# A change to a kernel

A Trainium2 kernel in Tile. Each change is traced through the code before it is run; then its result is given, and at the end why.

## The inputs

From the reference program:

~~~python
D_MODEL = 1024
BATCH = 1
SEQ = 512
DEPTH = 1
CHUNK = 64
D_CONV = 1024
CONV_WIDTH = 3
HEAD_DIM = 64
N_HEADS = 16
D_ATT = N_HEADS * HEAD_DIM
Q_BLOCK = 128
N_GROUPS = 4
EXPERTS_PER_GROUP = 8
N_EXPERTS = N_GROUPS * EXPERTS_PER_GROUP
TOP_K = 2
D_EXPERT = 512
MOE_BLOCK = 256
EPS = 1e-6
SPLITS = (D_CONV, D_CONV, D_CONV, D_ATT, D_ATT, D_ATT, N_HEADS, D_MODEL, D_MODEL)
D_IN_PROJ = sum(SPLITS)
kernel_name = "hybrid_conv_fox_hiermoe_block"
_drawn_inputs = setup_inputs
def setup_inputs(seed: int = 0) -> dict:
    key = jax.random.key(seed)
    ks = jax.random.split(key, 20)
    f32 = jnp.float32
    nrm = lambda k, shape, fan: jax.random.normal(k, shape, f32) * (fan ** -0.5)
    return {
        "x": jax.random.normal(ks[0], (BATCH, SEQ, D_MODEL), f32),
        "norm_mix_g": 1.0 + 0.02 * jax.random.normal(ks[1], (D_MODEL,), f32),
        "w_in": nrm(ks[2], (D_MODEL, D_IN_PROJ), D_MODEL),
        "conv_w": nrm(ks[3], (CONV_WIDTH, D_CONV), CONV_WIDTH),
        "conv_b": 0.01 * jax.random.normal(ks[4], (D_CONV,), f32),
        "b_forget": jax.random.uniform(ks[5], (N_HEADS,), f32, 1.0, 6.0),
        "w_conv_out": nrm(ks[6], (D_CONV, D_MODEL), D_CONV),
        "w_att_out": nrm(ks[7], (D_ATT, D_MODEL), D_ATT),
        "w_out": nrm(ks[8], (D_MODEL, D_MODEL), D_MODEL),
        "norm_ffn_g": 1.0 + 0.02 * jax.random.normal(ks[9], (D_MODEL,), f32),
        "w_router_group": nrm(ks[10], (D_MODEL, N_GROUPS), D_MODEL),
        "w_router_expert": nrm(ks[11], (N_GROUPS, D_MODEL, EXPERTS_PER_GROUP), D_MODEL),
        "w_e_gate": nrm(ks[12], (N_EXPERTS, D_MODEL, D_EXPERT), D_MODEL),
        "w_e_up": nrm(ks[13], (N_EXPERTS, D_MODEL, D_EXPERT), D_MODEL),
        "w_e_down": nrm(ks[14], (N_EXPERTS, D_EXPERT, D_MODEL), D_EXPERT),
        "norm_final_g": 1.0 + 0.02 * jax.random.normal(ks[15], (D_MODEL,), f32),
    }
def setup_inputs(seed=0):
    import zlib
    import numpy as np
    out = dict(_drawn_inputs(seed))
    spreads = {}
    factors = {'conv_b': 4.929, 'norm_final_g': 2.864}
    for name, (base, spread) in spreads.items():
        noise = np.random.default_rng([zlib.crc32(name.encode()), seed]).standard_normal(out[name].shape)
        drawn = base * np.exp(spread * noise) if base else spread * noise
        out[name] = __import__('jax').numpy.asarray(drawn.astype(out[name].dtype))
    for name, factor in factors.items():
        out[name] = (out[name] * factor).astype(out[name].dtype)
    return out
~~~

## The kernel

This version passes the check below. Parts that the changes do not touch are left out, as marked.

~~~python
import math
from contextlib import ExitStack
from itertools import islice
import numpy as np
import concourse.bass as bass
import concourse.bacc as _bacc
import concourse.tile as _tile
from concourse import bass_utils, mybir
from concourse.masks import make_identity
from concourse._compat import with_exitstack
F32 = mybir.dt.float32
F32R = mybir.dt.float32r
BF = mybir.dt.bfloat16
I32 = mybir.dt.int32
U32 = mybir.dt.uint32
AF = mybir.ActivationFunctionType
ALU = mybir.AluOpType
AX = mybir.AxisListType
PSUM = bass.MemoryType.PSUM
DRAM = bass.MemoryType.DRAM
P = 128
T = 512
D = 1024
NK = D // P
NTB = T // P
NH = 16
DH = 64
EPS = 1e-6
CW = 256
NEG = -1e30
BIG = 1 << 16
NB_B = 6
NHALF, XHALF = 5, 1
GRP = 3
GROUPS = [2] + [3] * 10
ORDER = [p + 16 * j for p in range(16) for j in range(2)]
COL_B, COL_C, COL_U = 0, 1024, 2048
COL_Q, COL_K, COL_V = 3072, 4096, 5120
COL_F, COL_GC, COL_GA = 6144, 6160, 7184
@with_exitstack
def block_kernel(ctx, tc, x, norm_mix_g, w_in, conv_w, conv_b, b_forget, w_conv_out,
                 w_att_out, w_out, norm_ffn_g, w_router_group, w_router_expert,
                 w_e_gate, w_e_up, w_e_down, norm_final_g, out, dbg=None):
    nc = tc.nc
    x = x[0]
    out = out[0]
    const = ctx.enter_context(tc.tile_pool(name="const", bufs=1))
    dram = ctx.enter_context(tc.tile_pool(name="dram", bufs=1, space=DRAM))
    identf = const.tile([P, P], F32, name="identf")
    make_identity(nc, identf)
    identb = const.tile([P, P], BF, name="identb")
    nc.vector.tensor_copy(identb, identf)
    maskb = const.tile([P, P], BF, name="maskb")
    nc.gpsimd.memset(maskb, 0.0)
    nc.gpsimd.affine_select(out=maskb, in_=maskb, pattern=[[-1, P]], compare_op=ALU.is_ge,
                            fill=NEG, base=0, channel_multiplier=1)
    eps_t = const.tile([P, 1], F32, name="eps_t")
    nc.vector.memset(eps_t, EPS)
    wrm = const.tile([P, P], BF, name="wrm")
    nc.vector.memset(wrm, 0.0)
    def warm(ps, n, rhs=None):
        if rhs is None:
            ps, rhs = ps.rearrange("p (a b) -> p a b", b=P), wrm.unsqueeze(1).to_broadcast([P, T // P, P])
        for _ in range(n):
            nc.tensor.matmul(ps, wrm, rhs, start=True, stop=True)
    wraw = ctx.enter_context(tc.tile_pool(name="wraw", bufs=2))
    whl = ctx.enter_context(tc.tile_pool(name="whl", bufs=NHALF))
    ph1 = ExitStack()
    hpool = ph1.enter_context(tc.tile_pool(name="hpool", bufs=1))
    psp = ph1.enter_context(tc.tile_pool(name="psp", bufs=2, space=PSUM))
    def split(src, hi, lo, eng=nc.vector):
        nc.scalar.activation(hi, src, AF.Copy)
        eng.tensor_sub(lo, src, hi.bitcast(F32))
    HK = NK // 2
    def half(name, pool=whl):
        return (pool.tile([P, HK * CW], F32R, tag="whi", name=f"whi_{name}"),
                pool.tile([P, HK * CW], F32R, tag="wlo", name=f"wlo_{name}"))
    def load_w(src, name):
        return split_w(load_raw(src, name), name)
    def load_raw(src, name):
        raw = wraw.tile([P, NK, CW], F32, tag="wraw", name=f"raw_{name}")
        nc.sync.dma_start(raw, src.rearrange("(k p) f -> p k f", p=P))
        return raw
    def split_w(raw, name):
        res = ([], [])
        for i in range(2):
            hl = [t.rearrange("p (k f) -> p k f", k=HK) for t in half(f"{name}_{i}")]
            split(raw[:, i * HK:(i + 1) * HK], hl[0], hl[1])
            for r, t in zip(res, hl):
                r.append(t)
        return res
    def blk(t, k, sl):
        return t[k // HK][:, k % HK, sl] if isinstance(t, list) else t[:, k, sl]
    def mm3(ps, lhs, rhs, lsl, rsl, mid=None):
        i = 0
        for k in range(NK):
            if k == HK and mid:
                mid()
            for a, b in ((0, 0), (0, 1), (1, 0)):
                nc.tensor.matmul(ps, blk(lhs[a], k, lsl), blk(rhs[b], k, rsl),
                                 start=i == 0, stop=i == 3 * NK - 1)
                i += 1
    hT = (hpool.tile([P, NK, T], F32R, name="hT_hi"), hpool.tile([P, NK, T], F32R, name="hT_lo"))
    def rsqrt_steps(pairs, pool):
        cs = []
        for i, (dst, ss) in enumerate(pairs):
            v, vh, y, t = (pool.tile([P, ss.shape[1]], F32, tag=f"rs_{c}{i}", name=f"rs_{c}{i}") for c in "vhyt")
# ... lines 108 to 129 left out
    def rsqrt(pairs, pool):
        for _ in rsqrt_steps(pairs, pool):
            pass
    attx = ExitStack()
    att = attx.enter_context(tc.tile_pool(name="att", bufs=2, side="right"))
    ps_s = attx.enter_context(tc.tile_pool(name="ps_s", bufs=2, space=PSUM))
    ps_t = attx.enter_context(tc.tile_pool(name="ps_t", bufs=2, space=PSUM))
    ps_o = attx.enter_context(tc.tile_pool(name="ps_o", bufs=2, space=PSUM))
    def pt_tile(a, i):
        return att.tile([P, 1408], F32R, tag=f"PT{a}{i}", name=f"PT{a}{i}", bufs=1)
    def p_tile(name):
        return att.tile([P, 1280], F32, tag="P", name=name)
    vv = {}
    def v_tiles(g):
        for j in range(2):
            vv[2 * g + j] = att.tile([P, NTB, 2, 2, DH], F32R, tag="v", name=f"v{2 * g + j}", bufs=3)
    def v_out(g, t0, ps):
        n = ps.shape[1]
        for j in range(2):
            hi, lo = (vv[2 * g + j][:, t0:t0 + n, :, a] for a in range(2))
            pj = ps[:, :, j * P:(j + 1) * P].rearrange("p t (r d) -> p t r d", r=2)
            nc.scalar.activation(hi, pj, AF.Copy)
            nc.vector.tensor_sub(lo, pj, hi.bitcast(F32))
    qk = {}
    def qk_mm(nm, pair, w, early=False):
        ps = (ps_o if early else psp).tile([P, T], F32, tag="o" if early else "proj", name=f"ps{nm}{pair}")
        j = pair % 2
        mm3(ps, w, hT, slice(j * P, (j + 1) * P), slice(0, T))
        return ps
    def qk_out(nm, pair, ps):
        if nm == "q":
            sc = 1.0 / math.sqrt(DH)
            qs = att.tile([P, 2, T], F32R, tag="q", name=f"q{pair}", bufs=3)
        else:
            kh = att.tile([P, 2, T], F32R, tag="khi", name=f"khi{pair}", bufs=3)
            kl = att.tile([P, T], F32R, tag="klo", name=f"klo{pair}", bufs=3)
# ... lines 166 to 176 left out
    def proj_qk(g):
        for nm, c0 in (("q", COL_Q), ("k", COL_K)):
            w = load_w(w_in[:, c0 + g * CW:c0 + (g + 1) * CW], f"{nm}{g}")
            for pair in (2 * g, 2 * g + 1):
                qk_out(nm, pair, qk_mm(nm, pair, w))
                yield
    NV = 4 * NK
    cols = const.tile([P, NV], F32, name="cols")
    ncd = dram.tile([NH, T], F32, name="ncd")
    with tc.tile_pool(name="s0", bufs=2) as s0:
        xs = [s0.tile([P, D], F32, name=f"xt{tb}", bufs=1) for tb in range(NTB)]
        gmix = s0.tile([P, D], F32, name="gmix", bufs=1)
        vrow = s0.tile([NV, P], F32, name="vrow", bufs=1)
        bfb = s0.tile([P, NH], F32, name="bfb", bufs=1)
        fz = s0.tile([P, NTB, NH], F32, name="fz", bufs=1)
        VW = CW + NH
        with tc.manual_schedule():
            nc.sync.dma_start(xs[0], x[0:P])
            nc.scalar.dma_start(gmix, norm_mix_g.rearrange("(o d) -> o d", o=1).to_broadcast([P, D]))
            sq0 = s0.tile([P, 1], F32, name="sq0", bufs=1)
            nc.scalar.activation(sq0, eps_t, AF.Square)
            raws, vw = [], ([], [])
            for i in range(2):
                raw = p_tile(f"raw_v{i}")[:, 0:HK * VW].rearrange("p (k f) -> p k f", k=HK)
                src = w_in[i * T:(i + 1) * T].rearrange("(k p) f -> p k f", p=P)
                nc.sync.dma_start(raw[:, :, 0:CW], src[:, :, COL_V:COL_V + CW])
                nc.scalar.dma_start(raw[:, :, CW:VW], src[:, :, COL_F:COL_F + NH])
                raws.append(raw)
                if i == 0:
                    nc.sync.dma_start(xs[1], x[P:2 * P])
# ... lines 207 to 216 left out
            ss = [s0.tile([P, 1], F32, name=f"ss{tb}", bufs=1) for tb in range(NTB)]
            rstd = [s0.tile([P, 1], F32, name=f"rstd{tb}", bufs=1) for tb in range(NTB)]
            psv = {}
            def square(tb):
                sq = s0.tile([P, D], F32, tag="sq", name="sq", bufs=1)
                nc.scalar.activation(sq, xs[tb], AF.Square, accum_out=ss[tb])
            def factors(*tbs):
                return rsqrt_steps([(rstd[tb], ss[tb]) for tb in tbs], s0)
            pts = {}
            def scale_x(tb, h):
                hs = slice(h * T, (h + 1) * T)
                nc.vector.scalar_tensor_tensor(xs[tb][:, hs], xs[tb][:, hs], rstd[tb], gmix[:, hs],
                                               op0=ALU.mult, op1=ALU.mult)
            def transp_x(tb):
                for k4 in range(2):
                    pt = ps_t.tile([P, 4, P], F32, tag="t", name="pt")
                    for k in range(4):
                        kk = 4 * k4 + k
                        nc.tensor.transpose(pt[:, k], xs[tb][:, kk * P:(kk + 1) * P], identf)
                    pts[k4] = pt
            def split_x(tb, k4):
                ks, ts_ = slice(4 * k4, 4 * k4 + 4), slice(tb * P, (tb + 1) * P)
                nc.scalar.activation(hT[0][:, ks, ts_], pts[k4], AF.Copy)
                nc.vector.tensor_sub(hT[1][:, ks, ts_], pts[k4], hT[0][:, ks, ts_].bitcast(F32))
            def lo_v(i):
                for eng, ks in ((nc.vector, slice(0, 2)), (nc.gpsimd, slice(2, 4))):
                    eng.tensor_sub(vw[1][i][:, ks], raws[i][:, ks], vw[0][i][:, ks].bitcast(F32))
            def v_mm(tb, i):
                if i == 0:
                    psv[tb] = (psp if tb % 2 else ps_o).tile([P, 1, VW], F32, tag="proj" if tb % 2 else "o",
                                                             name=f"psv{tb}")
                for a, b in ((0, 0), (1, 0), (0, 1)):
                    for k in range(i * HK, (i + 1) * HK):
                        nc.tensor.matmul(psv[tb][:, 0], blk(hT[a], k, slice(tb * P, (tb + 1) * P)),
                                         blk(vw[b], k, slice(0, VW)),
                                         start=k == 0 and a == b, stop=k == NK - 1 and b == 1)
            def v_end(tb):
                v_out(0, tb, psv[tb])
                nc.vector.tensor_add(fz[:, tb], psv[tb][:, 0, CW:VW], bfb)
            warm(ps_o.tile([P, T], F32, tag="o", name="pwarm0"), 20)
# ... lines 257 to 260 left out
            scale_x(0, 1)
            nc.scalar.activation(vw[0][0], raws[0], AF.Copy)
            lo_v(0)
            transp_x(0)
# ... lines 265 to 269 left out
            list(islice(f1, 4))
            nc.gpsimd.tensor_copy(vw[0][1][:, 2:4], raws[1][:, 2:4])
            nc.scalar.activation(vw[0][1][:, 0:2], raws[1][:, 0:2], AF.Copy)
            list(islice(f1, 2))
            lo_v(1)
# ... lines 275 to 310 left out
            pv = ps_s.tile([P, T], F32, tag="s", name="pv")
# ... lines 312 to 315 left out
            az, e, e2, s, s2, acc = (s0.tile([P, NTB, NH], F32, name=f"f_{c}", bufs=1)
# ... lines 317 to 332 left out
            pf = ps_t.tile([NH, T], F32, tag="t", name="pf")
            for tb in range(NTB):
                nc.tensor.transpose(pf[:, tb * P:(tb + 1) * P], acc[:, tb], identf)
            zero = s0.tile([NH, T], F32, name="zero", bufs=1)
            nc.gpsimd.memset(zero, 0.0)
            ncum = s0.tile([NH, T], F32, name="ncum", bufs=1)
# ... lines 339 to 343 left out
    opool = ph1.enter_context(tc.tile_pool(name="opool", bufs=1))
    NSG = 3
    sgp = opool.tile([P, NSG, T], F32, name="sgp")
    def gate_units():
        for fb in range(NSG):
            if fb % 2 == 0:
                w = load_w(w_in[:, COL_GA + fb * P:COL_GA + fb * P + CW], f"ga{fb}")
            ps = psp.tile([P, T], F32, tag="proj", name=f"pga{fb}")
            mm3(ps, w, hT, slice((fb % 2) * P, (fb % 2 + 1) * P), slice(0, T))
            nc.scalar.activation(sgp[:, fb], ps, AF.Sigmoid)
            yield
    oT = (opool.tile([P, NK, T], F32R, tag="ohi", name="oT_hi"),
          opool.tile([P, NK, T], F32R, tag="olo", name="oT_lo"))
    PT_OFF = (0, 512, 896, 1152)
    PT_Q0 = (0, 128, 256, 256)
    P_OFF = (0, 128, 384, 768)
    with attx:
# ... lines 361 to 366 left out
        def proj_v(g):
            w = load_w(w_in[:, COL_V + g * CW:COL_V + (g + 1) * CW], f"v{g}")
            v_tiles(g)
            for t2 in range(2):
                ps = psp.tile([P, 2, CW], F32, tag="proj", name=f"psv{g}_{t2}")
                for j in range(2):
                    tb = 2 * t2 + j
                    mm3(ps[:, j], hT, w, slice(tb * P, (tb + 1) * P), slice(0, CW))
                v_out(g, 2 * t2, ps)
                yield
        def gen_units():
            for g in range(1, 4):
                gen = proj_qk(g)
                yield from islice(gen, 3)
                yield from proj_v(g)
                yield from gen
            yield from gate_units()
        st = {}
        def scores(h):
# ... lines 386 to 388 left out
            nct = att.tile([P, T], F32, tag="nct", name=f"nct{h}")
            nc.scalar.dma_start(nct, ncd[h:h + 1].to_broadcast([P, T]))
            Pt = p_tile(f"P{h}")
            mx = att.tile([P, NTB], F32, tag="mx", name=f"mx{h}")
            sm = att.tile([P, NTB], F32, tag="sm", name=f"sm{h}")
            for qb in range(NTB):
                kw = (qb + 1) * P
                n = max(kw, 256)
                ps = ps_s.tile([P, T], F32, tag="s", name=f"s{h}_{qb}")
# ... lines 398 to 415 left out
        def transp(h):
            Pt = st.pop(h)
            PT = PTs[h % 2]
            for kb in range(NTB):
                ps = ps_t.tile([P, T], F32, tag="t", name=f"t{h}_{kb}")
                n = (NTB - kb) * P
                for qb in range(kb, NTB):
                    nc.tensor.transpose(ps[:, (qb - kb) * P:(qb - kb + 1) * P],
                                        Pt[:, P_OFF[qb] + kb * P:P_OFF[qb] + (kb + 1) * P], identf)
                o = PT_OFF[kb] + (P if kb == 3 else 0)
                nc.scalar.activation(PT[0][:, o:o + n], ps[:, :n], AF.Copy)
                nc.vector.tensor_sub(PT[1][:, o:o + n], ps[:, :n], PT[0][:, o:o + n].bitcast(F32))
        def pvmm(h):
            pair, r = h // 2, (h % 2) * DH
            v = vv[pair]
            PT = PTs[h % 2]
            po = ps_o.tile([P, T], F32, tag="o", name=f"o{h}")
# ... lines 433 to 440 left out
            of = att.tile([P, T], F32, tag="of", name=f"of{h}", bufs=1)
# ... lines 442 to 447 left out
        def run_units(upto):
            nonlocal done
            while done < upto:
                next(units)
                done += 1
        NU = 18 + NSG
# ... lines 454 to 464 left out
    x2p = ctx.enter_context(tc.tile_pool(name="x2p", bufs=1, side="right"))
    rt = ctx.enter_context(tc.tile_pool(name="rt", bufs=1, side="right"))
    h2d = dram.tile([T, D], F32, name="h2d")
    iot512 = rt.tile([P, T], F32, name="iot512")
    iotf = iot512[:, 0:P]
    me8s = rt.tile([P, NTB, 8], F32, name="me8s")
    exs = rt.tile([P, NTB, 5], F32, name="exs")
    cnt = rt.tile([P, 32], F32, name="cnt")
    cmi = rt.tile([P, 1], I32, name="cmi")
    M12s = rt.tile([P, NTB, 2, 32], BF, name="M12s")
    A12 = rt.tile([P, NTB, 2, DH], BF, name="A12")
    rks = rt.tile([P, NTB, 2], F32, name="rks")
    rs2 = rt.tile([P, NTB], F32, name="rs2")
    gfd = rt.tile([P, 32], F32, name="gfd")
    gidx = rt.tile([P, 16], I32, name="gidx")
    xos = ExitStack()
    ps_a = xos.enter_context(tc.tile_pool(name="ps_a", bufs=2, space=PSUM, side="right"))
    mgs = ExitStack()
    mga = mgs.enter_context(tc.tile_pool(name="mga", bufs=1, side="right"))
    if True:
        mT = (mga.tile([P, NK, T], F32R, name="mT_hi"), mga.tile([P, NK, T], F32R, name="mT_lo"))
        with tc.tile_pool(name="mg", bufs=2, side="right") as mg, \
                tc.tile_pool(name="ps_m", bufs=4, space=PSUM) as ps_m:
            ioti = mg.tile([P, T], I32, tag="sg", name="ioti")
            nc.gpsimd.iota(ioti, pattern=[[1, T]], base=0, channel_multiplier=0)
            nc.vector.tensor_copy(iot512, ioti)
            m = x2p.tile([P, NK, T], F32, name="m")
            x2 = m.rearrange("p (b k) t -> p b (k t)", b=NTB)
            def gated(w_src, src, col, last):
                for c in range(D // CW):
# ... lines 495 to 502 left out
                    for j in range(2):
                        fb = 2 * c + j
                        sl = slice(j * P, (j + 1) * P)
                        if last or fb >= NSG:
                            pg = ps_m.tile([P, T], F32, tag="m", name=f"pg{col}_{fb}")
                            mm3(pg, wg, hT, sl, slice(0, T))
                            sg = mg.tile([P, T], F32, tag="sg", name=f"sg{col}_{fb}")
# ... lines 510 to 512 left out
                        py = ps_m.tile([P, T], F32, tag="m", name=f"py{col}_{fb}")
                        mm3(py, wy, src, sl, slice(0, T))
                        if not last:
                            nc.vector.tensor_mul(m[:, fb], py, sg)
                        else:
                            nc.vector.tensor_mul(sg, py, sg)
                            nc.vector.tensor_add(m[:, fb], m[:, fb], sg)
                            split(m[:, fb], mT[0][:, fb], mT[1][:, fb])
# ... lines 521 to 523 left out
            tT = (opool.tile([P, NK, T], F32R, tag="ohi", name="tT_hi"),
                  opool.tile([P, NK, T], F32R, tag="olo", name="tT_lo"))
            for c in range(D // CW):
                pcs = {}
                for nm, col in (("c", COL_C), ("u", COL_U), ("b", COL_B)):
                    w = load_w(w_in[:, col + c * CW:col + (c + 1) * CW], f"{nm}{c}")
                    for j in range(2):
                        fb = 2 * c + j
                        ps = ps_m.tile([P, T], F32, tag="m", name=f"p{nm}{fb}")
                        mm3(ps, w, hT, slice(j * P, (j + 1) * P), slice(0, T))
                        if nm == "c":
                            cs = mg.tile([P, T], F32, tag="cs", name=f"cs{fb}")
                            nc.scalar.activation(cs, ps, AF.Copy)
                            pcs[j] = cs
                        elif nm == "u":
                            zz = mg.tile([P, T + 2], F32, tag="zz", name=f"zz{fb}")
                            nc.vector.memset(zz[:, 0:2], 0.0)
                            nc.vector.tensor_mul(zz[:, 2:], ps, pcs[j])
                            acc = mg.tile([P, T], F32, tag="acc", name=f"acc{fb}")
# ... lines 543 to 555 left out
        wrawb = ctx.enter_context(tc.tile_pool(name="wrawb", bufs=NB_B))
        whx = ctx.enter_context(tc.tile_pool(name="whx", bufs=XHALF))
        xtp = ctx.enter_context(tc.tile_pool(name="xtp", bufs=1))
# ... lines 559 to 561 left out
        def chunk_ap(part, n, i):
            e = ORDER[n]
            src = w_e_down[e, i * CW:(i + 1) * CW] if part == "d" else \
                (w_e_gate if part == "g" else w_e_up)[e, i * T:(i + 1) * T]
            return src.rearrange("(k p) f -> p k f", p=P)
        def chunk(part, n, i, raw=None, eng=nc.sync):
            if raw is None:
                c = nchunk[0]
                nchunk[0] += 1
                pool = early[c] if c < len(early) else late[(c - len(early)) % len(late)]
                name = f"raw_{part}{ORDER[n]}_{i}"
                raw = (moa.tile([P, NK * CW], F32, tag="X", name=name, bufs=1) if pool is None else
                       pool.tile([P, NK * CW], F32, tag="wraw", name=name))
            src = chunk_ap(part, n, i)
            v = raw.rearrange("p (k f) -> p k f", k=src.shape[1])
            eng.dma_start(v, src)
            return v
# ... lines 579 to 592 left out
        held = [("u", 0, 1), ("d", 0, 0), ("d", 0, 1)]
        loads = [u for u in uses if u not in held]
        def prefetch(n, eng=nc.sync):
            for _ in range(n):
                u = loads.pop(0)
                loaded[u] = chunk(*u, eng=eng)
        def load_held(us, eng=nc.sync, parts=range(2)):
            for u in us:
                if u[0] == "u":
                    loaded[u] = chunk(*u, raw=moa.tile([P, NK * CW], F32, tag="XT", name="raw_u"))
                    continue
                if u not in loaded:
                    loaded[u] = [moa.tile([P, D], F32, tag="Y", name=f"yraw{i}") if u[2] == 0 else
                                 xtp.tile([P, D], F32, tag=f"xt{i + 2}", name=f"xraw{i}") for i in range(2)]
                for i in parts:
                    eng.dma_start(loaded[u][i], chunk_ap(*u)[:, i])
        def take():
            u = uses.pop(0)
            while u not in loaded:
                prefetch(1)
            return loaded.pop(u)
        def rows(raws):
            return [raw[i] if isinstance(raw, list) else raw[:, i] for raw in raws for i in range(2)]
        nhalf = [0]
        def split_hi(raw, i, name):
            pool = whl if nhalf[0] % (NHALF + XHALF) != 1 else whx
            nhalf[0] += 1
            hl = [t.rearrange("p (k f) -> p k f", k=2) for t in half(f"{name}_{i}", pool)]
            nc.scalar.activation(hl[0], raw[:, 2 * i:2 * i + 2], AF.Copy)
            return hl
        def split_lo(raw, i, hl, eng=nc.vector):
            eng.tensor_sub(hl[1], raw[:, 2 * i:2 * i + 2], hl[0].bitcast(F32))
            return hl
        def split_half(raw, i, name, early=False):
            return split_lo(raw, i, split_hi(raw, i, name), nc.gpsimd if early else nc.vector)
        rx = xos.enter_context(tc.tile_pool(name="rx", bufs=1))
        xo_ = xos.enter_context(tc.tile_pool(name="xo", bufs=2))
        ps_b = xos.enter_context(tc.tile_pool(name="ps_b", bufs=2, space=PSUM))
        ps_c = xos.enter_context(tc.tile_pool(name="ps_c", bufs=2, space=PSUM))
        if True:
            gffn = rx.tile([P, D], F32, name="gffn")
            nc.sync.dma_start(gffn, norm_ffn_g.rearrange("(o d) -> o d", o=1).to_broadcast([P, D]))
            wr = rx.tile([P, NK, 40], F32, name="wr")
            nc.vector.memset(wr[:, :, 36:40], 0.0)
            gcol = rx.tile([P, NK], F32, name="gcol")
# ... lines 638 to 643 left out
            vhl = rx.tile([P, NTB, 2], F32, name="vhl")
            onesb = rx.tile([P, P], BF, name="onesb")
            nc.vector.memset(onesb, 1.0)
            trib = rx.tile([P, P], BF, name="trib")
            nc.gpsimd.affine_select(out=trib, in_=onesb, pattern=[[1, P]], compare_op=ALU.is_gt,
                                    fill=0.0, base=0, channel_multiplier=-1)
            gl = rx.tile([P, NTB, 5], F32, name="gl")
            sst = rx.tile([P, NTB, 4], F32, name="sst")
            pads = rx.tile([P, 40], BF, name="pads")
            nc.vector.memset(pads[:, 0:36], 0.0)
            nc.vector.memset(pads[:, 36:40], NEG / P)
            vf = rx.tile([DH, 32], F32, name="vf")
            vi = rx.tile([P, NTB], I32, name="vi")
            nc.gpsimd.iota(vi, pattern=[[P, NTB]], base=0, channel_multiplier=1)
            vs = rx.tile([P, 2, NTB], I32, name="vs")
# ... lines 659 to 663 left out
            NCH = D // CW
            x2T = [xtp.tile([P, 2, T], F32, tag=f"xt{c}", name=f"x2T{c}") for c in range(NCH)]
            def x2_block(c, tb, w, mid=None):
                cs = slice(c * CW, (c + 1) * CW)
                ps = ps_a.tile([P, CW], F32, tag="a", name=f"px{c}_{tb}")
                mm3(ps, mT, w, slice(tb * P, (tb + 1) * P), slice(0, CW), mid)
                nc.vector.tensor_add(x2[:, tb, cs], ps, x2[:, tb, cs])
                sq = xo_.tile([P, CW], F32, tag="sq", name="sq2")
                nc.scalar.activation(sq, x2[:, tb, cs], AF.Square, accum_out=sst[:, tb, c:c + 1])
            def x2_transp(c, tb):
                pt = ps_b.tile([P, 2, P], F32, tag="b", name="pt2")
                for k in range(2):
                    nc.tensor.transpose(pt[:, k], x2[:, tb, c * CW + k * P:c * CW + (k + 1) * P], identf)
                nc.scalar.activation(x2T[c][:, :, tb * P:(tb + 1) * P], pt, AF.Copy)
            def gain_rows(tb, c0, c1):
                eng = nc.gpsimd if tb >= 2 else nc.vector
                eng.tensor_mul(h2s[tb][:, c0:c1], x2[:, tb, c0:c1], gffn[:, c0:c1])
            def store_rows(tb):
                (nc.sync if tb == NTB - 1 else nc.scalar).dma_start(h2d[tb * P:(tb + 1) * P], h2s[tb])
            def norm_steps():
                ss = xo_.tile([P, NTB], F32, name="ss2", bufs=1)
                nc.vector.reduce_sum(ss, sst, axis=AX.X)
                yield
                yield from rsqrt_steps([(rs2, ss)], xo_)
            def exps():
                for tb in range(NTB):
                    nc.scalar.activation(exs[:, tb], gl[:, tb], AF.Exp, scale=rs2[:, tb:tb + 1])
            xgs = []
            pslot = ps_c.tile([DH, 64], F32, tag="slot", name="pslot", bufs=1)
            pls = {}
            def logits(tb, k0, k1):
                if tb not in pls:
                    pls[tb] = ps_c.tile([P, 40], F32, tag="pl", name=f"pl{tb}")
                if k0 == 0:
                    nc.tensor.matmul(pls[tb], onesb, pads, start=True, stop=False)
                for k in range(k0, k1):
                    nc.tensor.matmul(pls[tb], x2T[k // 2][:, k % 2, tb * P:(tb + 1) * P], wr[:, k],
                                     start=False, stop=k == NK - 1)
            def route_steps(tb):
                def small(shape, name, dt=F32):
                    return xo_.tile([P] + shape, dt, tag=name, name=f"{name}{tb}", bufs=2)
# ... lines 705 to 723 left out
                pr = ps_b.tile([P, 32], F32, tag="b", name=f"pr{tb}")
# ... lines 725 to 729 left out
                B = small([2, 2, 32], "B", BF)
# ... lines 731 to 744 left out
            def upto(gen, mark=None):
                for m in gen:
                    if mark is not None and m == mark:
                        return
            def weave(gen, mark, other):
                for m in gen:
                    if isinstance(m, str) and m == mark:
                        return
                    next(other, None)
            def load_o(c):
                return c, load_w(w_out[:, c * CW:(c + 1) * CW], f"o{c}")
            def block(o, tb):
                x2_block(o[0], tb, o[1])
# ... lines 758 to 767 left out
            def h2_tile(tb):
                h2s[tb] = xo_.tile([P, D], F32, tag="h2", name="h2")
# ... lines 770 to 780 left out
        with tc.manual_schedule():
            r = {}
            def mid0():
                x2_transp(3, 1)
                logits(0, 0, NK)
                r[0] = route_steps(0)
                upto(r[0], "rank")
# ... lines 788 to 790 left out
            def mid1():
                x2_transp(2, 2)
                upto(r[0], "slot")
                logits(1, 0, NK)
                r[1] = route_steps(1)
                upto(r[1], "rank")
# ... lines 797 to 799 left out
            def mid2():
                x2_transp(3, 2)
                upto(r[0])
                upto(r[1], "slot")
# ... lines 804 to 809 left out
            def mid3():
                x2_transp(2, 3)
                upto(r[1])
            x2_block(3, 3, o3[1], mid3)
            mgs.close()
            moa = ctx.enter_context(tc.tile_pool(name="moa", bufs=2, side="right"))
# ... lines 816 to 828 left out
            for i in range(2):
                xg = xtp.tile([P, D], F32, tag=f"xt{i}", name=f"xg{i}")
# ... lines 831 to 844 left out
            pc = ps_b.tile([P, 32], F32, tag="b", name="pc")
# ... lines 846 to 850 left out
            cmx = xo_.tile([P, 1], F32, name="cmx", bufs=1)
# ... lines 852 to 854 left out
    mo = ctx.enter_context(tc.tile_pool(name="mo", bufs=2, side="right"))
    ps_x = ctx.enter_context(tc.tile_pool(name="ps_x", bufs=2, space=PSUM))
    ps_g = ctx.enter_context(tc.tile_pool(name="ps_g", bufs=2, space=PSUM))
    ps_y = ctx.enter_context(tc.tile_pool(name="ps_y", bufs=2, space=PSUM))
    ps_k = ctx.enter_context(tc.tile_pool(name="ps_k", bufs=2, space=PSUM))
    XTs = {}
    def gather(p):
        nc.gpsimd.indirect_dma_start(
            out=xgs[p % 2], out_offset=None, in_=h2d,
            in_offset=bass.IndirectOffsetOnAxis(ap=gidx[:, p:p + 1], axis=0),
            bounds_check=T - 1, oob_is_err=False)
    def make_xT(p):
        XT = moa.tile([P, NK, 2, P], F32R, tag="XT", name=f"XT{p}")
        for k4 in range(2):
            pt = ps_x.tile([P, 4, 2, DH], F32, tag="x", name=f"pxt{p}_{k4}")
            for k in range(4):
                kk = 4 * k4 + k
                nc.tensor.transpose(pt[:, k], xgs[p % 2][:, kk * P:(kk + 1) * P], identf)
            s = slice(4 * k4, 4 * k4 + 4)
            nc.scalar.activation(XT[:, s, :, 0:DH], pt, AF.Copy)
            nc.vector.tensor_sub(XT[:, s, :, DH:P], pt, XT[:, s, :, 0:DH].bitcast(F32))
        XTs[p] = XT
    wsl = rt.tile([DH, 32], F32, name="wsl")
    rsl = rt.tile([DH, 32], F32, name="rsl")
    rsd = dram.tile([T, 1], F32, name="rsd")
    wts = rt.tile([P, 2, NTB], F32, name="wts")
    wtd = dram.tile([2 * T, 1], F32, name="wtd")
    def token_weights():
        sg = rt.tile([P, NTB], F32, name="sg")
        nc.vector.reduce_sum(sg, exs[:, :, 0:4], axis=AX.X)
        nc.vector.scalar_tensor_tensor(sg, exs[:, :, 4], 1.0, sg, op0=ALU.add, op1=ALU.mult)
        nc.vector.reciprocal(wts[:, 0], sg)
        nc.vector.tensor_mul(wts[:, 1], wts[:, 0], exs[:, :, 4])
    def slot_parts():
        w6 = mo.tile([P, 2, 3, 2, NTB], BF, name="w6", bufs=1)
        r = mo.tile([P, 2, 2, NTB], F32, name="wr_", bufs=1)
# ... lines 891 to 898 left out
        for tb in range(NTB):
            for c in range(2):
                B6 = mo.tile([P, 6, 32], BF, tag="B6", name="B6", bufs=2 * NTB)
# ... lines 902 to 905 left out
    def slot_mm(B6s):
        pw = ps_y.tile([DH, 192], F32, tag="y", name="pw")
        for i, (a, b) in enumerate(B6s):
            nc.tensor.matmul(pw, a, b, start=i == 0, stop=i == len(B6s) - 1)
        return pw
    def slot_weights_sum(pw):
        pw = pw.rearrange("p (a b e) -> p a b e", a=2, b=3)
        ws_ = mo.tile([DH, 2, 32], F32, name="ws_", bufs=1)
        nc.vector.tensor_copy(ws_, pw[:, :, 0])
        for i in (1, 2):
            nc.vector.tensor_add(ws_, ws_, pw[:, :, i])
        nc.vector.tensor_copy(rsl, ws_[:, 1])
        nc.vector.tensor_mul(wsl, ws_[:, 0], ws_[:, 1])
    ny = [0]
    def y_tile(name):
        i = ny[0] % (GRP + 2)
        ny[0] += 1
        if i == 0:
            return mo.tile([P, D], F32R, tag="Y", name=name, bufs=1)
        if i < 3:
            return xtp.tile([P, D], F32R, tag=f"xt{i + 1}", name=name)
        return moa.tile([P, D], F32R, tag="Y", name=name)
    def up_mm(ps, hl, i, XT, j):
        for k in range(2):
            for n in range(2):
                nc.tensor.matmul(ps, XT[:, 2 * i + k, j], hl[n][:, k],
                                 start=i == 0 and k == 0 and n == 0, stop=i == 3 and k == 1 and n == 1)
    def split_down(name, pool=False):
        raw = take().rearrange("p k (n t) -> p (k n) t", n=2)
        return [split_half(raw, i, name, pool and i == 0) for i in range(2)]
    def fold(ps, name):
        t = mo.tile([DH, T], F32, tag="t" + name, name="t" + name, bufs=1)
        nc.scalar.activation(t, ps[DH:P], AF.Copy)
        nc.vector.tensor_add(t, t, ps[0:DH])
        return t
    def transpose_h(h):
        hTt = mo.tile([P, 4, DH], F32, tag="hTe", name="hTe")
        pt = ps_x.tile([P, 4, DH], F32, tag="x", name="pht")
        for f in range(4):
            nc.tensor.transpose(pt[:, f], h[:, f * P:(f + 1) * P], identf[:DH, :DH])
        nc.scalar.activation(hTt, pt, AF.Copy)
        return hTt
    def down_mm(hTt, raws, n, between=None):
        py = ps_y.tile([DH, T], F32, tag="y", name="py")
        for f in range(4):
            if f == 3 and between:
                between()
            nc.tensor.matmul(py, hTt[:, f], raws[f][:, n * T:(n + 1) * T],
                             start=f == 0, stop=f == 3)
        return py
    def rows_out(Y, py, n):
        ns = slice(n * T, (n + 1) * T)
        nc.scalar.activation(Y[0:DH, ns], py, AF.Copy)
        nc.vector.tensor_sub(Y[DH:P, ns], py, Y[0:DH, ns].bitcast(F32))
    def slot_map(e, eng=nc.vector):
        S = mo.tile([P, T], F32R, tag="S", name=f"S{e}", bufs=GRP + 2)
        eng.tensor_scalar(S, iot512, gfd[:, e:e + 1], None, op0=ALU.is_equal)
        return S
    def combine_unit(group, u, pool=None):
        tb, ns = u // 2, slice(u % 2 * T, (u % 2 + 1) * T)
        pool = pool or ps_k
        ps = pool.tile([P, T], F32, tag="k" if pool is ps_k else "g", name="pk")
        for i, (S, Y) in enumerate(group):
            nc.tensor.matmul(ps, S[:, tb * P:(tb + 1) * P], Y[:, ns],
                             start=i == 0, stop=i == len(group) - 1)
        nc.vector.tensor_add(x2[:, tb, ns], ps, x2[:, tb, ns])
    def load_gfin():
        gfin = xtp.tile([P, D], F32, tag="xt0", name="gfin")
        nc.gpsimd.dma_start(gfin, norm_final_g.rearrange("(o d) -> o d", o=1).to_broadcast([P, D]))
        return gfin
    ovs = dram.tile([1024, 1], I32, name="ovs")
    eidd = dram.tile([16, 1], I32, name="eidd")
    def ov_tables():
        def tiny(name, shape, dt=F32):
            return mo.tile(shape, dt, name=name, bufs=1)
# ... lines 981 to 1024 left out
    def ov_loop(novi):
# ... lines 1026 to 1029 left out
        ta, tb, *raws = [wrawb.tile([P, NK * CW], F32, tag="wraw", name=f"raw_o{i}") for i in range(4)]
        with tc.For_i(0, nov, 1) as o:
            def tiny(name, dt=F32):
                return mo.tile([DH, 1], dt, name="o_" + name, bufs=1)
            si = tiny("si", I32)
            nc.gpsimd.dma_start(si, ovs[bass.ds(o * DH, DH)])
            ei = mo.tile([1, 1], I32, name="o_ei", bufs=1)
# ... lines 1037 to 1059 left out
            for k4 in range(2):
                pt = ps_x.tile([P, 4, DH], F32, tag="x", name="pto")
# ... lines 1062 to 1064 left out
            def wload(src, i):
                raw = raws[i]
                h = src.shape[1] // 2
                v = raw.rearrange("p (k f) -> p k f", k=h // P)
                nc.sync.dma_start(v, src[bass.ds(er, 1), i * h:(i + 1) * h].rearrange("o (k p) f -> p (o k) f", p=P))
                return v
            gu = []
            for src in (w_e_gate, w_e_up):
                ps = ps_g.tile([P, T], F32, tag="g", name="pso")
# ... lines 1074 to 1085 left out
            for n in range(2):
                py = down_mm(hTo, wd, n)
                nc.scalar.activation(yo[:, n * T:(n + 1) * T], py, AF.Copy, scale=wo)
            for i in range(NTB):
                for n in range(2):
                    ns = slice(n * T, (n + 1) * T)
                    ps = ps_k.tile([P, T], F32, tag="k", name="pko")
                    nc.tensor.matmul(ps, So[:, i * P:(i + 1) * P], yo[:, ns], start=True, stop=True)
                    nc.vector.tensor_add(x2[:, i, ns], ps, x2[:, i, ns])
    with tc.manual_schedule():
# ... lines 1096 to 1101 left out
        tw = mo.tile([P, 1], F32, name="tw", bufs=1)
        nc.scalar.activation(tw, eps_t, AF.Silu)
        warm(ps_k.tile([P, T], F32, tag="k", name="pwarm"), 12,
# ... lines 1105 to 1116 left out
        group, full, units = [], None, []
        sizes = GROUPS[::-1]
        for n, e in enumerate(ORDER):
            j, p = n % 2, n // 2
            XT = XTs[p]
            quota = -(-len(units) // max(1, sizes[-1] - 1 - len(group))) if full else 0
            def some_units(k):
                nonlocal quota
                for _ in range(min(k, quota)):
                    combine_unit(full, units.pop(0))
                    quota -= 1
            pg = ps_g.tile([P, T], F32, tag="g", name=f"pg{e}")
# ... lines 1129 to 1133 left out
            if n == 31:
                gs.append(split_half(raw, 1, f"g{e}b"))
            if prev is not None:
                hTt = transpose_h(prev[1])
            if 0 < n < 31:
                gs.append(split_half(raw, 1, f"g{e}b"))
            some_units(1)
            if 0 < n < 31:
                raws = rows([take(), take()])
            if n > 0:
                raw = take()
                us = [split_half(raw, i, f"u{e}a", n == 31 and i == 1) for i in range(2)]
            else:
                us = us0
            if 0 < n < 31:
                ep = prev[0]
                Y = y_tile(f"Y{ep}")
                py = down_mm(hTt, raws, 0)
            for i in range(2, 4):
                up_mm(pg, gs[i], i, XT, j)
            raw = take()
            us += [split_half(raw, i, f"u{e}b") for i in range(2)]
            if 0 < n < 31:
                rows_out(Y, py, 0)
            if n == 0:
                raw = take()
                gs = [split_half(raw, i, f"g{ORDER[1]}a") for i in range(2)]
            a = fold(pg, "a")
            nc.scalar.activation(a, a, AF.Silu, scale=rsl[:, e:e + 1])
            some_units(1)
            if 0 < n < 31:
                py = down_mm(hTt, raws, 1)
                S = slot_map(ep)
                rows_out(Y, py, 1)
            some_units(1)
            if j == 1 and p + 1 < 16:
                make_xT(p + 1)
                if p + 2 < 16:
                    gather(p + 2)
            if 0 < n < 31:
                raw = take()
                gs = [split_half(raw, i, f"g{ORDER[n + 1]}a") for i in range(2)]
            pu = ps_g.tile([P, T], F32, tag="g", name=f"pu{e}")
            for i in range(4):
                up_mm(pu, us[i], i, XT, j)
                if i % 2 and n < 31:
                    some_units(1)
            if n == 31:
                raws = rows([take(), take()])
                Y = y_tile("Yk")
                py = down_mm(hTt, raws, 0)
                ws = split_down("dl0")
            u = fold(pu, "u")
            nc.vector.scalar_tensor_tensor(u, u, wsl[:, e:e + 1], a, op0=ALU.mult, op1=ALU.mult)
            some_units(8)
            if 0 < n < 31:
                group.append((S, Y))
                if len(group) == sizes[-1]:
                    assert not units
                    full, group, units = group, [], list(range(2 * NTB))
                    sizes.pop()
            last, prev = prev, (e, u)
        gfin = load_gfin()
        S, Sl = slot_map(last[0], nc.gpsimd), slot_map(prev[0], nc.gpsimd)
        ws += split_down("dl1", True)
        rows_out(Y, py, 0)
        hl = mo.tile([P, 4, 2, DH], F32R, tag="S", name="hl", bufs=GRP + 2)
        pt = ps_x.tile([P, 4, DH], F32, tag="x", name="phl")
        def transp_l():
            for f in range(4):
                nc.tensor.transpose(pt[:, f], prev[1][:, f * P:(f + 1) * P], identf[:DH, :DH])
        py = down_mm(hTt, raws, 1, transp_l)
        nc.scalar.activation(hl[:, :, 0], pt, AF.Copy)
        nc.vector.tensor_sub(hl[:, :, 1], pt, hl[:, :, 0].bitcast(F32))
        rows_out(Y, py, 1)
        nc.scalar.activation(tw, eps_t, AF.Sqrt)
        group.append((S, Y))
        Y = y_tile("Yl")
        def down_l(n):
            py = ps_y.tile([P, T], F32, tag="y", name="pyl")
            for f in range(4):
                for b in range(2):
                    nc.tensor.matmul(py, hl[:, f].rearrange("p a d -> p (a d)"), ws[f][b][:, n],
                                     start=f == 0 and b == 0, stop=f == 3 and b == 1)
            return py
        def rows_l(py, n):
            ns = slice(n * T, (n + 1) * T)
            t = mo.tile([P, T], F32, tag="S", name="tl", bufs=GRP + 2)
            nc.scalar.activation(Y[0:DH, ns], py[0:DH], AF.Copy)
            nc.vector.tensor_sub(t[DH:P], py[0:DH], Y[0:DH, ns].bitcast(F32))
            nc.vector.tensor_add(Y[DH:P, ns], t[DH:P], py[DH:P])
        group.append((Sl, Y))
        assert not units
        os_ = [moa.tile([P, 2, D], F32, tag="XT", name=f"fo{i}") for i in range(2)]
        os_ = [o[:, i] for o in os_ for i in range(2)]
        ss = mo.tile([P, NTB, 2], F32, name="fin_ss", bufs=1)
        v, vh, rt_, y, t, r = (mo.tile([P, NTB], F32, name=f"fin_{c}", bufs=1)
                               for c in ("v", "vh", "rt", "y", "t", "r"))
        nadd = [0]
        def add(tb, h):
            hs = slice(h * T, (h + 1) * T)
            nadd[0] += 1
            combine_unit(group, 2 * tb + h, (ps_k, ps_g)[nadd[0] % 2])
            jk = mo.tile([P, T], F32, tag="S", name="jk", bufs=GRP + 2)
            nc.scalar.activation(jk, x2[:, tb, hs], AF.Square, scale=1.0 / 32, accum_out=ss[:, tb, h:h + 1])
        def steps(t0):
            tt = slice(t0, t0 + 2)
            nc.vector.scalar_tensor_tensor(v[:, tt], ss[:, tt, 0], EPS, ss[:, tt, 1], op0=ALU.add, op1=ALU.add)
            nc.scalar.activation(rt_[:, tt], v[:, tt], AF.Sqrt)
            nc.vector.tensor_scalar_mul(vh[:, tt], v[:, tt], -0.5)
            yield
            nc.vector.reciprocal(y[:, tt], rt_[:, tt])
            yield
            nc.vector.tensor_mul(t[:, tt], y[:, tt], y[:, tt])
            nc.vector.tensor_mul(t[:, tt], t[:, tt], vh[:, tt])
            yield
            nc.vector.scalar_tensor_tensor(r[:, tt], t[:, tt], 1.5, y[:, tt], op0=ALU.add, op1=ALU.mult)
            yield
        def gain(tb, h):
            hs = slice(h * T, (h + 1) * T)
            nc.gpsimd.tensor_mul(os_[tb][:, hs], x2[:, tb, hs], gfin[:, hs])
        def store(tb, hs=slice(0, D)):
            nc.sync.dma_start(out[tb * P:(tb + 1) * P, hs], os_[tb][:, hs])
        p0, p1 = down_l(0), down_l(1)
        rows_l(p0, 0)
        rows_l(p1, 1)
        add(0, 0)
        add(1, 0)
        gain(0, 0)
        gain(1, 0)
        add(0, 1)
        gain(0, 1)
        add(1, 1)
        gain(1, 1)
        add(2, 0)
        f01, f23 = steps(0), steps(2)
        next(f01)
        add(2, 1)
        next(f01)
        add(3, 0)
        gain(3, 0)
        add(3, 1)
        gain(3, 1)
        list(f01)
        nc.vector.tensor_scalar_mul(os_[0], os_[0], r[:, 0:1])
# ... lines 1279 to 1292 left out
    with tc.If(cmv > DH):
        ov_loop(ov_tables())
        for tb in range(NTB):
            jk = moa.tile([P, D], F32, tag="Y", name="o_jk")
            so = mo.tile([P, 1], F32, tag="o_so", name="o_so")
            nc.scalar.activation(jk, x2[:, tb], AF.Square, accum_out=so)
            rsqrt([(rs2[:, tb:tb + 1], so)], mo)
            ot = moa.tile([P, D], F32, tag="Y", name="o_out")
            nc.vector.scalar_tensor_tensor(ot, x2[:, tb], rs2[:, tb:tb + 1], gfin, op0=ALU.mult, op1=ALU.mult)
            nc.sync.dma_start(out[tb * P:(tb + 1) * P], ot)
_INS = ["x", "norm_mix_g", "w_in", "conv_w", "conv_b", "b_forget", "w_conv_out", "w_att_out", "w_out",
        "norm_ffn_g", "w_router_group", "w_router_expert", "w_e_gate", "w_e_up", "w_e_down",
        "norm_final_g"]
_OUTS = [((1, 512, 1024), "float32")]
def kernel(**inputs):
# ... lines 1308 to 1314 left out
    for name in _INS:
        a = _np.ascontiguousarray(inputs[name])
        arrays[f"in_{name}_dram"] = a
        args.append(nc.dram_tensor(f"in_{name}_dram", a.shape, _mybir.dt.from_np(a.dtype), kind="ExternalInput").ap())
    for i, (shape, dtype) in enumerate(_OUTS):
        dt = _mybir.dt.from_np(_np.dtype(dtype))
        args.append(nc.dram_tensor(f"out_{i}_dram", shape, dt, kind="ExternalOutput").ap())
# ... lines 1322 to 1326 left out
~~~

## The check

Each version is built for the chip and then run in the instruction-level simulator with its race detector on. The run must end, and the outputs must be finite and agree with the reference within bounds. A version can fail by a data race, a semaphore race, a deadlock, NaN or inf, wrong values, a read of memory that it has not written, or a refusal by the build. The simulator fills memory that was never written with NaN and refuses most reads of bytes that still belong to an earlier tile. Tile gives a tile its slot at its first write; tiles of one tag take their slots in the order in which the code first writes them, while other ready work may be reordered; a deadlock over slots is found when the kernel is built.

## Change 1, to the kernel above

~~~diff
--- before.py
+++ after.py
@@ -32,7 +32,7 @@
 NB_B = 6
 NHALF, XHALF = 5, 1
 GRP = 3
-GROUPS = [2] + [3] * 10
+GROUPS = [3] * 9 + [4, 1]
 ORDER = [p + 16 * j for p in range(16) for j in range(2)]
 COL_B, COL_C, COL_U = 0, 1024, 2048
 COL_Q, COL_K, COL_V = 3072, 4096, 5120
~~~

### Trace

1. The one hunk changes `GROUPS` from `[2] + [3] * 10` to `[3] * 9 + [4, 1]`. It touches `sizes = GROUPS[::-1]`, `quota`, `units`, `group`/`full`, tag "S" in `mo` (`bufs=GRP + 2` = 5), and the five Y slots of `y_tile` (`mo` "Y", `xt2`, `xt3`, two `moa` "Y"). It also moves the `ps_k` combine units in time. `GRP`, shapes and semaphores are unchanged.

2. The sum is 27 + 4 + 1 = 32, equal to 2 + 30. `sizes` = [1, 4, 3×9], popped from the end, so the order is nine 3s, then 4, then 1. Appends occur for `0 < n < 31`, giving 30 entries; trip n writes S and Y number n−1.
   - Old: groups close at n = 2, 5, ..., 29. Entry 29 and the two tail entries form the last 3.
   - New: groups close at n = 3, 6, ..., 27, consuming entries 0–26. Then `sizes[-1]` = 4.
   - Trips 28, 29 and 30 append entries 27, 28 and 29, so `len(group)` reaches only 3 and the group never closes in the loop.

3. Does `assert not units` fire? `quota = ceil(len(units) / max(1, sizes[-1] - 1 - len(group)))`.
   - n=4: len(group) = 0, divisor 2, quota 4. The calls `some_units(1)` and the closing `some_units(8)` spend it.
   - n=5: divisor 1, quota 4, leaving `units` empty before the close at n=6.
   - After n=27: n=28 has divisor 3 and quota 3 (5 left). n=29 has divisor 2 and quota 3 (2 left). n=30 has divisor 1 and quota 2 (0 left).
   - n=31: divisor `max(1, 0)`, quota 0. `sizes` stays non-empty.
   Both asserts hold.

4. Are the sums still right? The tail appends `(S, Y)` and `(Sl, Y)`, so the final group holds entries 27–31. `combine_unit` loops over `enumerate(group)` with `start=i == 0, stop=i == len(group) - 1`, so five matmuls accumulate into one [128, 512] fp32 bank. All 32 experts are added once, so the arithmetic is intact if slots allow.

5. Y slots, entry m in slot m % 5. Entry m is written at trip m+1 and reuses the slot of entry m−5.
   - First trips: entry 5 (n=6) needs entry 0, whose group drained at n=5.
   - Middle: entry 14 (n=15) needs entry 9, in group 9–11, which closed at n=12 and drained at n=14.
   - The delayed group 24–26 drains only in n=30. Entry 29 is written in n=30 and needs entry 24's release. Does the last unit precede that write?
   In n=30 the quota is 2. The first `some_units(1)` comes before `rows_out(Y, py, 0)`; the second comes after `a = fold(pg, "a")`. So `rows_out(Y, py, 0)` is written before unit 7, which still reads entry 24's Y.

6. Which slot is that? 29 % 5 = 4 and 24 % 5 = 4, tag "Y" of `moa` with `bufs=2`, held by entries 24 and 28 (28 % 5 = 3). Entry 28 is held until the tail.
   - Entry 29's first write, the ScalarE copy `Y[0:DH, ns]`, must wait for unit 7's matmuls on TensorE.
   - Unit 7 is written after `fold(pg, "a")` and the Silu, which follow that copy on ScalarE.
   - Its matmuls need a `ps_k` slot (`bufs=2`), freed by the VectorE add of unit 5 in n=29.
   - Earlier TensorE work in n=30 (`transpose_h`, `down_mm`, `up_mm`) needs operands written before `rows_out`.
   No cycle is evident here, so this spot can resolve by stalling.

7. S slots. Entry 29's S is written after the second `some_units(1)`, when entries 24–26 are releasable. After n=30, tag "S" holds entries 27, 28 and 29, all awaiting the final `add` calls. The tail then runs:
   - `S, Sl = slot_map(...)` brings the live count to 5 of 5.
   - `hl = mo.tile([P, 4, 2, DH], F32R, tag="S", ..., bufs=GRP + 2)` is a sixth tile.
   The old split had entry 29, S, Sl, `hl` and `tl`, exactly 5, which matches the constant.

8. Can any of the five release before `hl` is written? Each is read by every `combine_unit(group, ...)` in `add`, up to `add(3, 1)`. Every such unit includes `(Sl, Y)`, where `Yl` is written by `rows_l` from `down_l`, whose matmuls read `hl`. The chain is: `hl` write → free "S" slot → final units → `Yl` → `down_l` → `hl` write. The S tiles precede `hl` in write order within the tag, so reordering cannot break this. Even with `hl` placed first, `tl` and `jk` need the same tag.

9. Remaining Y slots: `Yk` (30) takes slot 0 after entry 25, and `Yl` (31) takes `xt2` after entry 26, both drained at n=30. Lines 1096–1133 are partly left out; the cycle uses printed lines only.

10. The asserts pass, the arithmetic is intact, and step 6 is at most a stall. Step 8 is a slot cycle on every schedule, met when the kernel is built, before any simulation. The forecast is a deadlock over tag "S".

Verdict before the run: it deadlocks (chance of passing: 2 in 100).

### Result

The version deadlocked.

~~~text
DeadlockException: Deadlock detected!
Tile hl_9547 (needed by I-9558, InstActivation from kernel.py::1206) is waiting for a slot of tag 'S' of pool 'mo' (bufs=5); all of that tag's slots are held by S14_9255, S15_9531, S29_9130, S30_9395, S31_9533.
If the tiles on a line above must be live at the same time, raise bufs= for their tag or give some of them another tag.
  line 1322, in kernel: with _tile.TileContext(nc) as tc:
~~~

## Trying a fix

Step 8 found it: `S29`, `S14`, `S30`, `S15`, `S31` are entries 27 to 31, filling bufs=5 before `hl_9547`. The 4 in `GROUPS` never closes. The repair combines entries 27–30 in the tail and writes `Sl` afterwards, giving groups of 4 and 1 without another slot.

~~~diff
--- before.py
+++ after.py
@@ -1195,5 +1195,5 @@
             last, prev = prev, (e, u)
         gfin = load_gfin()
-        S, Sl = slot_map(last[0], nc.gpsimd), slot_map(prev[0], nc.gpsimd)
+        S = slot_map(last[0], nc.gpsimd)
         ws += split_down("dl1", True)
         rows_out(Y, py, 0)
@@ -1209,4 +1209,8 @@
         nc.scalar.activation(tw, eps_t, AF.Sqrt)
         group.append((S, Y))
+        for u in range(2 * NTB):
+            combine_unit(group, u)
+        group = []
+        Sl = slot_map(prev[0], nc.gpsimd)
         Y = y_tile("Yl")
         def down_l(n):
~~~

At `hl`, tag "S" holds four maps, so the fifth slot is free. The eight added units read only entries 27–30, whose Y rows are already written; they release the maps before `Sl`, `tl` and `jk`. Every entry is still added once, and no space is added. The left-out final lines likely only call `add`, `gain` and `store`. A hidden fault in the moved order remains a small risk. Chance of passing: 90 in 100.

The patched version passed the check.

The run confirms the cure: the build finds an order and the outputs agree with the reference; it was not run on a chip. The change stays whole, with groups of 4 and 1. Given up is building `Sl` early on GpSimdE beside the tail's splits, and eight more additions to `x2` are made than in the failed version, which brings them back to the number before the change (eleven groups of eight units). "read only entries 27–30" leaves out `x2`, which `combine_unit` also reads. The forecast's `add`, `gain` and `store` remark guesses at left-out lines.

## Why change 1 failed

When every slot of its tag is held, a tile waits until the last uses (reads or writes) of some holder have run. If every holder has a use still to run that needs the waiting tile's data, no order exists. The tail reuses tag "S" for `hl`, `tl` and `jk`, so it relies on few open maps. Before the change, `[2] + [3] * 10` closed its last loop group at n = 29 and carried one entry over: three maps, with two slots left.

On a chip. The build stops while the instructions are being ordered, so no program exists and nothing reaches a chip.

The trace in hindsight. Steps 7 and 8 decided it, built on step 2's finding that the group of 4 never closes in the loop.

Step 6 left open whether entry 29's Y could block on entry 24's `moa` slot. The patched version leaves trip n = 30 as it was and runs to the end, so that spot is a stall at most. Steps 5 and 6 assumed that the left-out lines after `pg = ps_g.tile(...)` call no `some_units`.

To carry over. When a list of group sizes changes, run the last loop trips by hand to see how many entries reach the tail unclosed. Add the tail's own tiles of the same tag, compare with `bufs`, and check whether the holders' last uses depend on the tile still waiting for a slot.
